# A change to a kernel

A Trainium2 kernel in raw Bass. Each change is traced through the code before it is run; then its result is given, and at the end why.

## The inputs

From the reference program:

~~~python
D_MODEL = 1024
BATCH = 1
SEQ = 256
DEPTH = 1
PLE_DIM = 256
D_FF = 2816
FFN_RES_WEIGHT = 0.5
NORM_EPS = 1e-6
Q_BLOCK = 128
MLA_HEADS = 8
MLA_NOPE = 64
MLA_ROPE = 32
MLA_QK = MLA_NOPE + MLA_ROPE
MLA_V = 64
Q_LORA = 384
KV_LORA = 256
ROPE_BASE = 10000.0
SB_HEADS = 8
SB_HEAD_DIM = 64
SB_WIDTH = SB_HEADS * SB_HEAD_DIM
MLA_WIDTH = MLA_HEADS * MLA_V
COL_CQ = Q_LORA
COL_CKV = KV_LORA
COL_KROPE = MLA_ROPE
COL_SB = 3 * SB_WIDTH
COL_GATES = 2 * D_MODEL
IN_COLS = COL_CQ + COL_CKV + COL_KROPE + COL_SB + COL_GATES
SPLITS = list(np.cumsum([COL_CQ, COL_CKV, COL_KROPE, COL_SB])[:])
CHUNK = 64
EPS = 1e-6
N_HEADS = 16
N_KV_HEADS = 4
HEAD_DIM = 64
ROPE_DIM = HEAD_DIM // 4
ROPE_THETA = 500000.0
IDX_HEADS = 8
IDX_DIM = 64
TOPK_MAX = 256
SSD_D_INNER = 2 * D_MODEL
SSD_HEAD_DIM = 64
SSD_HEADS = SSD_D_INNER // SSD_HEAD_DIM
SSD_GROUPS = 4
SSD_STATE = 128
SSD_CONV = 4
SSD_XBC = SSD_D_INNER + 2 * SSD_GROUPS * SSD_STATE
N_EXPERT_GROUPS = 4
EXPERTS_PER_GROUP = 8
def setup_inputs(seed=0):
    out = dict(first_inputs(seed))
    for name, value in second_inputs(seed + 1).items():
        if name != "x":
            out[name + "_2"] = value
    return out
def setup_inputs(seed=0):
    import zlib
    import numpy as np
    out = dict(_drawn_inputs(seed))
    spreads = {}
    factors = {'ffn1_norm': 2.852,
     'mix_norm': 2.894,
     'q_latent_norm': 5.7,
     'kv_latent_norm': 4.305,
     'q_head_norm': 6.384,
     'k_head_norm': 5.091,
     'ffn2_norm': 3.634,
     'ple_norm': 45.32,
     'q_norm_2': 41.453,
     'k_norm_2': 45.699,
     'idx_k_norm_2': 15.123,
     'conv_b_2': 3.037,
     'ssd_norm_2': 26.608,
     'b_route_group_2': 31.72,
     'b_route_expert_2': 32.536,
     'd_skip_2': 2.889,
     'ffn_norm_2': 8.0}
    for name, (base, spread) in spreads.items():
        noise = np.random.default_rng([zlib.crc32(name.encode()), seed]).standard_normal(out[name].shape)
        drawn = base * np.exp(spread * noise) if base else spread * noise
        out[name] = __import__('jax').numpy.asarray(drawn.astype(out[name].dtype))
    for name, factor in factors.items():
        out[name] = (out[name] * factor).astype(out[name].dtype)
    return out
~~~

## The kernel

This version passes the check below. Parts that the changes do not touch are left out, as marked.

~~~python
from contextlib import ExitStack
import numpy as np
import concourse.bass as bass
from concourse import mybir
ALU = mybir.AluOpType
ACT = mybir.ActivationFunctionType
F32 = mybir.dt.float32
F32R = mybir.dt.float32r
I32 = mybir.dt.int32
AX = mybir.AxisListType.X
P = 128
T = 256
NT = T // P
D = 1024
# ... lines 15 to 19 left out
MH, NOPE, QK = 8, 64, 96
SBW = 512
H2, KVH2, HD = 16, 4, 64
IH = 8
TOPK = 64
KCHUNK = 64
DI, SH, SP, SG, SN = 2048, 32, 64, 4, 128
# ... lines 27 to 45 left out
SLAB = 2048
# ... lines 47 to 89 left out
    def add(name, w, lo, hi, kc=KD, k0=0):
# ... lines 91 to 93 left out
    for j, nm in enumerate(("sq", "sk", "sv")):
# ... lines 95 to 103 left out
        for nm, w in (("mla", "w_branch_mla"), ("sbr", "w_branch_sb")):
# ... lines 105 to 116 left out
    for nm, lo, hi in (("k", C2_K, C2_V), ("v", C2_V, C2_IQ), ("iq0", C2_IQ, C2_IQ + 256), ("iq1", C2_IQ + 256, C2_IK)):
# ... lines 118 to 145 left out
def laid_out(inputs):
    at = {name: np.asarray(inputs[name]) for name in _INS}
    cols = lambda v: v.reshape(-1, P).T
    out = {"const": constants(), "x": at["x"], "p": at["p"],
           "positions": np.ascontiguousarray(at["positions"].reshape(NT, P).T),
           "gains": np.ascontiguousarray(np.hstack([cols(at[name]) for name, _ in GAINS])),
           "rows": np.hstack([at[name].reshape(1, -1) for name, _ in ROWS])}
# ... lines 153 to 158 left out
    for nm in ("ffn1", "ffn2"):
        w = at[nm + "_w_in"][0].reshape(D, 2, NF, 256)
        out[nm + "_in"] = by_partition(np.transpose(w, (2, 1, 0, 3)))
        out[nm + "_out"] = by_partition(at[nm + "_w_out"][0].reshape(NF, 256, D))
# ... lines 163 to 166 left out
def two_blocks(nc, a, out):
    with ExitStack() as ctx:
        def sb(name, shape, dt=F32, scope=ctx):
            return scope.enter_context(nc.sbuf_tensor("sb_" + name, shape, dt))
        bank = [ctx.enter_context(nc.psum_tensor(f"bank{i}", [P, 512], F32)) for i in range(8)]
        sems = {}
        norms = ("n1", "n2", "n3", "n4", "n5", "n6")
        ffns = (("ffn1", NF), ("ffn2", NF), ("moe", NE))
        heads = ("hq", "hk", "ik", "k2", "q2")
        turned = ("hq", "hk", "iq", "ik", "k2", "q2")
        attn = (("mla", MH), ("dsa", H2))
        shared = [[("norm_" + k, [(nm + "_" + k, c if nm == "n1" or k not in ("hi", "lo") else NT * c) for nm in norms]) for k, c in
                   (("ss", NT), ("tr", KD // 2), ("hi", KD), ("r", NT), ("xn", NT), ("lo", KD))],
                  [("tile", [("t_x2", 1), ("t_x4", 1), ("t_x5", 1)])],
                  [("ffn_" + k, [(nm + "_" + k, n) for nm, n in ffns]) for k in ("silu", "mul", "h", "hh")],
                  [("ffn_x", [("ffn1_x", 4), ("ffn2_x", 4)]), ("ffn_acc", [("ffn1_acc", 3), ("ffn2_acc", 3)])],
                  [("head_" + k, [(nm + "_" + k, c) for nm in heads]) for k, c in (("sq", NT), ("red", NT), ("r", 1), ("scaled", 2))],
                  [("head_turn", [(nm + "_turn", 6) for nm in turned])],
# ... lines 185 to 188 left out
                  [("gate_sig", [("gsig", 4), ("g2sig", 4)]),
                   ("q_tr", [("qt_tr", 4), ("qt2_tr", 4)]), ("q_out", [("qt_ev", 4), ("qt2_ev", 4)]),
                   ("k_tr", [("kt_tr", 4), ("kt2_tr", 2)]), ("k_out", [("kt_ev", 4), ("kt2_ev", 2)]),
                   ("resid", [("x2", 4), ("x4", 4), ("x5", 4)]),
                   ("act_out", [("lat_ev", 3), ("sqk_ev", 4), ("sv_ev", 2), ("q_ev", 4), ("kv_ev", 8), ("gate_ev", 8),
                                ("pp_ev", 4), ("b2_ev", 10)]),
# ... lines 195 to 207 left out
        def S(name):
            sem = place.get(name, (name, 0))[0]
            if sem not in sems:
                sems[sem] = ctx.enter_context(nc.semaphore(sem))
            return sems[sem]
        def reach(name, count):
            base = place.get(name, (name, 0))[1]
            return S(name), count + base if base else count
# ... lines 216 to 237 left out
        aw = sb("aw", [P, 6, 384])
# ... lines 239 to 244 left out
        ident = const("ident")
        stat_at = {}
        def stat(name, n):
            if name not in stat_at:
                stat_at[name] = sum(v[1] for v in stat_at.values())
                stat_at[name] = (stat_at[name], n)
            at, _ = stat_at[name]
            assert at + n <= 320
            return st[:, at:at + n]
# ... lines 254 to 275 left out
        with ExitStack() as p2:
# ... lines 277 to 280 left out
            ssm = sb("ssm", [P, 10, SH], F32, p2)
            with ExitStack() as pa:
                QT2 = sb("QT2", [P, H2 // 2, T], F32, pa)
                KT2 = sb("KT2", [P, KVH2, T], F32, pa)
                IQT = sb("IQT", [P, IH // 2, T], F32, pa)
                IKT = sb("IKT", [P, T], F32, pa)
# ... lines 287 to 291 left out
            with ExitStack() as pa:
                IQ = sb("IQ", [P, NT, IH, HD], F32, pa)
                K2 = sb("K2", [P, NT, KVH2, HD], F32, pa)
                K2d = sb("K2d", [P, NT, KVH2, 2, HD], F32, pa)
                IKd = sb("IKd", [P, NT, 2, HD], F32, pa)
                IKW = sb("IKW", [P, NT, HD + IH], F32, pa)
# ... lines 298 to 323 left out
        Q2 = xn[:, :, :].rearrange("p t (h d) -> p t h d", d=HD)
# ... lines 325 to 328 left out
        Q1 = xn[:, :, 0:MH * QK].rearrange("p t (h d) -> p t h d", d=QK)
# ... lines 330 to 354 left out
        H = SLAB // 2
# ... lines 356 to 388 left out
        def load(sp, i, q=None, src=None):
            kc, ncol = (src.shape[1], src.shape[2]) if src is not None else slabs[i][1:]
            src = slabs[i][0] if src is None else src
            for h, (lo, hi) in enumerate(parts(kc)):
                if i >= NSLOT or q is not None:
                    n = h + 1 if q is not None or part_cols(i) == part_cols(i - NSLOT) else 2
                    sp.wait_ge(*reach("lo_done", 2 * (i - NSLOT) + n + (0 if q is None else q * 6)))
# ... lines 396 to 431 left out
        def hi_upto(name, k=0):
            n = min((slab_of[name] if isinstance(name, str) else name) + k + NSLOT, len(slabs))
            while nxt["hi"] < n:
                i = nxt["hi"]
                if moe <= i < over:
                    expert_hi(i, 0)
                    expert_hi(i, 1)
                else:
                    split_hi(i)
                nxt["hi"] += 1
        def lo_upto(name, k=0):
            n = min((slab_of[name] if isinstance(name, str) else name) + k + NSLOT, len(slabs))
            while nxt["lo"] < n:
                i = nxt["lo"]
                if moe <= i < over:
                    expert_lo(i, 0)
                    expert_lo(i, 1)
                else:
                    split_lo(i)
                nxt["lo"] += 1
# ... lines 452 to 454 left out
        def claim(b, sem, count):
            if owner[b] is not None:
                pe.wait_ge(*reach(owner[b][0], owner[b][1]))
            owner[b] = (sem, count)
# ... lines 459 to 506 left out
        def act_square(nm, t, ready=None):
            if ready is not None:
                act.wait_ge(*reach(*ready))
            act.activation(xn[:, t], X[:, t], ACT.Square, accum_out=stat("norm", 4)[:, t:t + 1]).then_inc(S(nm + "_ss"), 1)
        def act_turned(nm, t, gain, chunks=range(KD)):
            for c in chunks:
# ... lines 513 to 515 left out
                act.activation(Uh[:, c, tile_cols(t)], turn_out(nm, t, c), ACT.Copy, scale=gcol(gain, c)).then_inc(S(nm + "_hi"), 1)
        def dve_scaled(nm, t):
            dve.wait_ge(*reach(nm + "_r", t + 1))
            dve.tensor_scalar(xn[:, t], X[:, t], stat("norm", 4)[:, 2 + t:3 + t], None, ALU.mult).then_inc(S(nm + "_xn"), 1)
        def dve_turned(nm, t, gain, chunks=range(KD)):
# ... lines 521 to 603 left out
        def pe_ffn(nm, n):
# ... lines 605 to 616 left out
            def down(i, g, q=None, last=False):
                hh_, hl_ = (hh, hl) if not last else (hh_last, hl_last)
                pe.wait_ge(*reach("lo_done", 2 * (g + 1 + (0 if q is None else 3 * q))))
# ... lines 620 to 640 left out
        def act_ffn(nm, n, in_last=None):
# ... lines 642 to 660 left out
        def dve_ffn(nm, n, in_last=None):
# ... lines 662 to 969 left out
        def dve_experts(b, n, e0, s0):
            def low_out(s):
                for half in range(2):
                    dve.wait_ge(*reach("y_hi", 2 * s + half + 1))
                    c = slice(half * 512, (half + 1) * 512)
# ... lines 975 to 997 left out
        def pool_experts(n, s0):
# ... lines 999 to 1005 left out
                pool.wait_ge(*reach("x_add", 4 * s0))
                add(s0 - 1)
            else:
# ... lines 1009 to 1024 stand in the diff
            pool_rsqrt(stat(nm, NT * H), stat(nm, NT * H), d, nm + "_r")
        def dve_head_rsqrt(nm, buf, H, d):
            dve.wait_ge(*reach(nm + "_r", 1))
            r = stat(nm, NT * H).rearrange("p (t h) -> p t h", t=NT).unsqueeze(3).to_broadcast([P, NT, H, d])
            dve.tensor_tensor(buf, buf, r, ALU.mult).then_inc(S(nm + "_scaled"), 1)
        def dve_head_gain(nm, buf, H, d, gain):
            g = pb(gain).unsqueeze(1).unsqueeze(1).to_broadcast([P, NT, H, d])
            dve.wait_ge(*reach(nm + "_scaled", 1))
            dve.tensor_tensor(buf, buf, g, ALU.mult).then_inc(S(nm + "_scaled"), 1)
            dve.wait_ge(*reach(nm + "_scaled", 2))
        def dve_head_scale(nm, buf, H, d, gain):
            dve_head_rsqrt(nm, buf, H, d)
            dve_head_gain(nm, buf, H, d, gain)
        def dve_rope(nm, buf, H, lo, half, cos, sin):
            n = NT * H * half
            m = [scr[:, k * 256:k * 256 + n].rearrange("p (t h d) -> p t h d", t=NT, h=H) for k in range(4)]
            x1, x2 = buf[:, :, :, lo:lo + half], buf[:, :, :, lo + half:lo + 2 * half]
            c = cos.unsqueeze(2).to_broadcast([P, NT, H, half])
            s_ = sin.unsqueeze(2).to_broadcast([P, NT, H, half])
            for k, (x, f) in enumerate(((x1, c), (x2, s_), (x2, c), (x1, s_))):
                dve.tensor_tensor(m[k], x, f, ALU.mult).then_inc(S(nm + "_turn"), 1)
            dve.wait_ge(*reach(nm + "_turn", 4))
            dve.tensor_tensor(x1, m[0], m[1], ALU.subtract).then_inc(S(nm + "_turn"), 1)
            dve.tensor_tensor(x2, m[2], m[3], ALU.add).then_inc(S(nm + "_turn"), 1)
        def pe_attention(nm, H, qt, kt, v, ready, beside):
            for i in range(-1, H + 3):
                if i + 1 < H:
# ... lines 1052 to 1076 left out
        def dve_attention(nm, H, bias, scale, outh, outl, beside):
            mx, nmx, sm, rs = (stat(f"att_{k}", 32) for k in range(4))
            for i in range(H + 5):
                if i < H:
# ... lines 1081 to 1083 left out
                    for t, (lo, hi) in enumerate(((0, P), (P, 3 * P))):
                        dve.tensor_tensor_reduce(out=aw[:, i % 3, lo:hi], in0=bank[i % 2][:, lo:hi], in1=bias[:, lo:hi],
                                                 scale=1.0, scalar=-3e38, op0=ALU.add, op1=ALU.max,
# ... lines 1087 to 1090 left out
                if 1 <= i < H + 1:
# ... lines 1092 to 1095 left out
                    for t, (lo, hi) in enumerate(((0, P), (P, 3 * P))):
                        dve.tensor_scalar(aw[:, h % 3, lo:hi], aw[:, h % 3, lo:hi], rs[:, 2 * h + t:2 * h + t + 1], None,
# ... lines 1098 to 1104 left out
        def act_attention(nm, H, scale, outh, beside):
            nmx, sm = stat("att_1", 32), stat("att_2", 32)
            for i in range(H + 5):
                if i < H:
                    act.wait_ge(*reach(nm + "_nm", i + 1))
                    for t, (lo, hi) in enumerate(((0, P), (P, 3 * P))):
                        act.activation(aw[:, i % 3, lo:hi], aw[:, i % 3, lo:hi], ACT.Exp, bias=nmx[:, 2 * i + t:2 * i + t + 1],
                                       scale=scale, accum_out=sm[:, 2 * i + t:2 * i + t + 1]).then_inc(S(nm + "_exp"), 1)
                if 2 <= i < H + 2:
# ... lines 1114 to 1117 left out
                    act.activation(aw[:, 3 + h % 2, :], bank[3 + h % 2][:, 0:3 * P], ACT.Copy).then_inc(S(nm + "_ptc"), 1)
# ... lines 1119 to 1123 left out
        gate_bank = (6, 7, 6, 7, 2, 7, 2, 7)
        gate_half_at = {0: (0, 0), 1: (0, 1), 2: (1, 0), 3: (1, 1), 5: (2, 0), 7: (2, 1)}
        gate_seen = {2: 0, 4: 1, 8: 2}
# ... lines 1127 to 1138 stand in the diff
        def rt(name, n):
            if name not in rt_at:
                rt_at[name] = sum(v[1] for v in rt_at.values()), n
            at, _ = rt_at[name]
            assert at + n <= 3 * 384
            return awf[:, at:at + n]
# ... lines 1145 to 1213 left out
        def _(_e):
# ... lines 1215 to 1222 left out
            for c in range(KD):
                act.wait_ge(*reach("n1_tr", c // 2 + 1))
                act.activation(Uh[:, c], bank[4 + c // 2][:, c % 2 * T:(c % 2 + 1) * T], ACT.Copy,
                               scale=gcol("ffn1_norm", c)).then_inc(S("n1_hi"), 1)
# ... lines 1227 to 1229 left out
            act.dma_start(PB[:, :], a["rows"][0].partition_broadcast(P)).then_inc(S("ld_pb"), 16)
# ... lines 1231 to 1247 left out
            for t in range(NT):
                act.activation(xn[:, t, 0:QL], CQ[:, t, 0:QL], ACT.Square, accum_out=stat("lat", 4)[:, t:t + 1]).then_inc(S("lat_ss"), 1)
                act.activation(xn[:, t, QL:QL + KVL], CQ[:, t, QL:QL + KVL], ACT.Square,
                               accum_out=stat("lat", 4)[:, 2 + t:3 + t]).then_inc(S("lat_ss"), 1)
            for j, (nm, dst) in enumerate((("sq", sqT), ("sk", skT))):
                for i in range(2):
                    hi_upto(f"{nm}{i}")
                    used(act, f"{nm}{i}")
                    act.activation(dst[:, 2 * i:2 * i + 2].rearrange("p c n -> p (c n)"), bank[3 + 2 * j + i][:, :], ACT.Copy,
                                   scale=0.125 if nm == "sq" else 1.0).then_inc(S("sqk_ev"), 1)
# ... lines 1258 to 1262 left out
            for c in range(5):
                act.wait_ge(*reach("lt_tr", c // 2 + 1))
                gain = gcol("q_latent_norm", c) if c < 3 else gcol("kv_latent_norm", c - 3)
                act.activation(Lh[:, c], bank[1 + c // 2][:, c % 2 * T:(c % 2 + 1) * T], ACT.Copy, scale=gain).then_inc(S("lt_hi"), 1)
            for i in range(2):
                hi_upto(f"qup{i}")
                used(act, f"qup{i}")
                for t in range(NT):
                    act.activation(Q1[:, t, 4 * i:4 * i + 4].rearrange("p h d -> p (h d)"), bank[4 + 2 * i + t if i == 0 else t][:, 0:384],
                                   ACT.Copy).then_inc(S("q_ev"), 1)
            hi_upto("kvup")
# ... lines 1274 to 1279 left out
            act.wait_ge(*reach("q_ev", 4))
# ... lines 1281 to 1285 left out
            hi_upto("gate0")
            for i in range(8 + 6):
                if i < 8:
# ... lines 1289 to 1291 left out
                    act.activation(aw[:, i % 2], bank[i % 4][:, 0:384], ACT.Abs).then_inc(S("sb_l"), 1)
                    act.wait_ge(*reach("sb_l", 3 * i + 1))
                    act.activation(aw[:, i % 2], aw[:, i % 2], ACT.Exp, scale=-1.0).then_inc(S("sb_l"), 1)
                    act.wait_ge(*reach("sb_l", 3 * i + 2))
                    act.activation(aw[:, i % 2], aw[:, i % 2], ACT.Ln, bias=1.0).then_inc(S("sb_l"), 1)
                h = i - 3
                if 0 <= h < 8:
# ... lines 1299 to 1305 stand in the diff
                if i in gate_seen:
                    gate_out(gate_seen[i])
                    hi_upto(f"gate{gate_seen[i] + 1}")
                if i == 10:
                    for j in range(4):
                        act.wait_ge(*reach("qt_tr", j + 1))
                        act.activation(QT1[:, 2 * j:2 * j + 2].rearrange("p h n -> p (h n)"), bank[qt_bank[j]][0:QK, :],
# ... lines 1313 to 1317 left out
            def gates_seen(i):
                if i % 2 == 0 and 0 <= i < 10:
                    g = 3 + i // 2
                    gate_out(g)
                    hi_upto(f"gate{g + 1}" if g < 7 else "mla0")
            act_attention("mla", MH, QK ** -0.5, OMh, gates_seen)
            act.dma_start(aw[:, 0:2, 0:PLE], a["p"][0, 0].rearrange("(t p) n -> p t n", p=P)).then_inc(S("ld_p"), 16)
            act.preload_act_table(ACT.Sigmoid)
# ... lines 1326 to 1329 left out
            for q in range(4):
                hi_upto(f"sbr{q // 2}")
# ... lines 1332 to 1346 left out
            act.preload_act_table(ACT.Silu)
            act_ffn("ffn2", NF)
            act.preload_act_table(ACT.Sigmoid)
# ... lines 1350 to 1360 left out
            hi_upto("pgate1")
            ple_gate(0)
            ple_gate(1)
            hi_upto("pgate2")
            ple_gate(2)
            act_square("n5", 0, ("x4", 3))
            hi_upto("pgate3")
# ... lines 1368 to 1375 left out
            outs += [("k", 4, K2[:].rearrange("p t h d -> p t (h d)"), 256), ("v", 5, V2[:], 256),
                     ("iq0", 6, IQ[:, :, 0:4].rearrange("p t h d -> p t (h d)"), 256),
                     ("iq1", 7, IQ[:, :, 4:8].rearrange("p t h d -> p t (h d)"), 256),
                     ("ik_dt", 0, IKW[:], HD + IH), ("ik_dt", 0, ssm[:, 0:2], SH)]
            for nm, b, dst, n in outs:
# ... lines 1381 to 1390 stand in the diff
            act.activation(ssm[:, 2:4], ssm[:, 2:4], ACT.Exp, scale=-1.0).then_inc(S("dt_l"), 1)
            act.wait_ge(*reach("dt_l", 2))
            act.activation(ssm[:, 2:4], ssm[:, 2:4], ACT.Ln, bias=1.0).then_inc(S("dt_l"), 1)
            act.activation(ssm[:, 8], pb("a_log_2"), ACT.Exp).then_inc(S("dt_l"), 1)
            def gate2_out(g):
                hi_upto(f"g{g}")
                used(act, f"g{g}")
                dst = (G2a if g < 4 else G2)[:, 2 * g:2 * g + 2]
                act.activation(dst.rearrange("p c n -> p (c n)"), bank[gate2_bank[g]][:, :],
                               ACT.Copy).then_inc(S("g2_ev"), 1)
            def conv_copy(j):
                hi_upto(f"xbc{j}")
                used(act, f"xbc{j}")
                if j >= 2:
                    act.wait_ge(*reach("conv", 6 * (j - 1)))
                act.activation(sgh[:, j % 2], bank[xbc_bank(j)][:, :], ACT.Copy).then_inc(S("xb_ev"), 1)
            def conv_first(j):
                act.wait_ge(*reach("xb_ev", 3 * j + 1))
                for c in range(2):
# ... lines 1410 to 1429 stand in the diff
                conv_copy(j)
                conv_first(j)
                if j >= 2:
                    gate2_out(j - 2)
            nmx, sm = stat("att_1", 32), stat("att_2", 32)
            def dsa_exp(h):
                act.wait_ge(*reach("dsa_nm", h + 1))
                for t, (lo, hi) in enumerate(((0, P), (P, 3 * P))):
                    act.activation(aw[:, dsa_slot(h), lo:hi], aw[:, dsa_slot(h), lo:hi], ACT.Exp, bias=nmx[:, 2 * h + t:2 * h + t + 1],
                                   scale=HD ** -0.5, accum_out=sm[:, 2 * h + t:2 * h + t + 1]).then_inc(S("dsa_exp"), 1)
            def dsa_turned(h):
# ... lines 1441 to 1443 left out
                act.activation(aw[:, 3 + h % 2, :], bank[3 + h % 2][:, 0:3 * P], ACT.Copy).then_inc(S("dsa_ptc"), 1)
# ... lines 1445 to 1447 left out
            for q in range(H2 // 2 + 1):
# ... lines 1449 to 1452 left out
                if q < H2 // 2:
# ... lines 1454 to 1457 left out
                    dsa_turned(2 * q - 1)
                    conv_first(3 + q)
                hi_upto(f"xbc{4 + q}" if q < H2 // 2 else "g2")
# ... lines 1461 to 1482 stand in the diff
                used(act, nm)
                dst = BA[:, 2 * u:2 * u + 2] if u < 4 else G2[:, 2 * u:2 * u + 2]
                act.activation(dst.rearrange("p c n -> p (c n)"), bank[7][:, :], ACT.Copy).then_inc(S("side_ev"), 1)
            for u in range(8):
                if u < 6:
                    hi_upto(f"wa{u}" if u < 4 else f"g{u}")
                for k in range(2):
                    n = 2 * u + k
                    act.wait_ge(*reach("seg", n + 1))
                    act.activation(EM(n), EM(n), ACT.Exp).then_inc(S("seg_e"), 1)
# ... lines 1493 to 1497 left out
            act.preload_act_table(ACT.Silu)
            for c in range(8):
                hi_upto(f"z{c}")
# ... lines 1501 to 1506 left out
                if c % 2:
                    act.wait_ge(*reach("yz", c + 1))
                    for t in range(NT):
                        act.wait_ge(*reach("yg_ss", 2 * (c // 2) + t)) if c > 1 or t else act.wait_ge(*reach("seg_m", 16))
                        act.activation(awf[:, 0:512], XS[:, t, c // 2 * 512:c // 2 * 512 + 512], ACT.Square,
                                       accum_out=stat("yg", 8)[:, 4 * t + c // 2:4 * t + c // 2 + 1]).then_inc(S("yg_ss"), 1)
            gate2_out(6)
            gate2_out(7)
            for j in range(8):
                act.wait_ge(*reach("yt_tr", j + 1))
                for c in range(2):
                    act.activation(YTh[:, 2 * j + c], bank[j % 4][:, c * T:(c + 1) * T], ACT.Copy,
                                   scale=gcol("ssd_norm_2", 2 * j + c)).then_inc(S("yt_hi"), 1)
# ... lines 1520 to 1541 left out
            act.activation(rt("gexp", 8), rt("gexp", 8), ACT.Exp).then_inc(S("r_e"), 1)
            for c in range(KD):
                act.wait_ge(*reach("su_mm", c + 1))
                act.activation(SUh[:, c].rearrange("p g n -> p (g n)"), bank[su_bank[c]][:, :], ACT.Copy,
                               scale=gcol("ffn_norm_2", c)).then_inc(S("su_hi"), 1)
            act.wait_ge(*reach("r_d", 1))
            act.activation(rt("d", 2), rt("d", 2), ACT.Exp).then_inc(S("r_e"), 1)
# ... lines 1549 to 1560 left out
            with act.If(flag != 0):
# ... lines 1562 to 1564 left out
                for c in range(KD):
                    act.wait_ge(*reach("su_mm", KD + c // 4 + 1))
                    act.activation(SUh[:, c, 0], bank[4 + c // 4][:, c % 4 * P:(c % 4 + 1) * P], ACT.Copy,
                                   scale=gcol("ffn_norm_2", c)).then_inc(S("su_hi"), 1)
# ... lines 1569 to 1572 left out
        def _(_e):
# ... lines 1574 to 1674 left out
            for j in range(4):
                dve.wait_ge(*reach("kt_tr", j + 1))
                dve.tensor_copy(KT1[:, 2 * j:2 * j + 2].rearrange("p h n -> p (h n)"), bank[kt_bank[j]][0:QK, :]).then_inc(S("kt_ev"), 1)
# ... lines 1678 to 1704 left out
            def add_and_turn(names, tile_done, done, nm, gain):
# ... lines 1706 to 1708 left out
                lo_upto(names[2])
# ... lines 1710 to 1732 left out
            lo_upto("pgate1")
            ple_add(0)
            ple_add(1)
            lo_upto("pgate2")
            ple_add(2)
            dve_scaled("n5", 0)
            dve_turned("n5", 0, "attn_norm_2", range(0, 4))
            ple_add(3)
            dve_turned("n5", 0, "attn_norm_2", range(4, KD))
# ... lines 1742 to 1784 stand in the diff
                    if h:
                        dve.wait_ge(*reach("ix_a", 2 * h - 1 + t))
                    else:
                        dve.wait_ge(*reach("iws", 1))
                    acc = const("admit") if h == 0 else SCO
                    dve.scalar_tensor_tensor(SCO[:, lo:hi], aw[:, h % 3, lo:hi], iws[:, t, h:h + 1], acc[:, lo:hi], ALU.mult,
                                             ALU.add).then_inc(S("ix_a"), 1)
            def conv(j):
                for s_ in range(1, TAPS):
                    for c in range(2):
                        ch = 2 * j + c
                        dve.wait_ge(*reach("xb_ev", 3 * j + 3))
                        if s_ > 1:
                            dve.wait_ge(*reach("conv", 6 * j + 2 * (s_ - 2) + c + 1))
                        dve.scalar_tensor_tensor(XC[:, ch, s_:T], sgh[:, j % 2, c * T:(c + 1) * T - s_],
                                                 gcol("conv_w_2", (TAPS - 1 - s_) * NX + ch), XC[:, ch, s_:T], ALU.mult,
                                                 ALU.add).then_inc(S("conv"), 1)
            top8 = stat("top8", 16)
            dve.wait_ge(*reach("ix_a", 2 * IH))
            for r in range(TOPK // 8):
                for t, (lo, hi) in enumerate(((0, P), (P, 3 * P))):
                    if r:
                        dve.wait_ge(*reach("topk_taken", 2 * r - 1 + t))
                    dve.max(top8[:, 8 * t:8 * t + 8], SCO[:, lo:hi]).then_inc(S("topk_max"), 1)
# ... lines 1809 to 1822 stand in the diff
                if h >= 4:
                    dve.wait_ge(*reach("dsa_pt", h - 3))
                for t, (lo, hi) in enumerate(((0, P), (P, 3 * P))):
                    dve.tensor_tensor_reduce(out=aw[:, dsa_slot(h), lo:hi], in0=bank[h % 3][:, lo:hi], in1=SELB[:, lo:hi],
                                             scale=1.0, scalar=-3e38, op0=ALU.add, op1=ALU.max,
                                             accum_out=mx[:, 2 * h + t:2 * h + t + 1]).then_inc(S("dsa_mx"), 1)
                dve.wait_ge(*reach("dsa_mx", 2 * h + 2))
                dve.tensor_scalar(nmx[:, 2 * h:2 * h + 2], mx[:, 2 * h:2 * h + 2], -HD ** -0.5, None,
# ... lines 1831 to 1837 left out
            for q in range(H2 // 2 + 1):
                if q < H2 // 2:
                    dsa_max(2 * q)
                    dsa_max(2 * q + 1)
                if q >= 2:
                    dsa_out_lo(q - 2)
# ... lines 1844 to 1855 stand in the diff
            dve.tensor_tensor(ssm[:, 7], ssm[:, 6], ssm[:, 4], ALU.subtract).then_inc(S("acs"), 1)
            for t in range(NT):
                dve.wait_ge(*reach("cb_mm", t + 1))
                dve.tensor_tensor(CBM[:, t], bank[(6, 7)[t]].rearrange("p (g n) -> p g n", g=SG),
# ... lines 1860 to 1865 stand in the diff
                    if u < 6:
                        lo_upto(f"wa{u}" if u < 4 else f"g{u}")
                    for k in range(2):
# ... lines 1869 to 1873 left out
                        for h in range(4):
                            hc = slice(h * P, (h + 1) * P)
                            last = dve.tensor_scalar(EM(n)[:, hc], bank[n % 4][:, hc], ssm[:, 4 + t, h0 + h:h0 + h + 1], 0.0,
                                                     ALU.subtract, ALU.min)
                        last.then_inc(S("seg"), 1)
                    for k in range(2):
# ... lines 1880 to 1883 left out
                        dve.tensor_tensor(e3, e3, CBM[:, t, g].unsqueeze(1).to_broadcast([P, 4, P]), ALU.mult).then_inc(S("seg_m"), 1)
                if u >= 1:
# ... lines 1886 to 1891 left out
                    if t:
# ... lines 1893 to 1895 left out
                        dve.tensor_tensor(sgh[:, 0].rearrange("p (h n) -> p h n", h=8), bank[6].rearrange("p (h n) -> p h n", h=8),
                                          ssm[:, 9, 8 * g:8 * g + 8].unsqueeze(2).to_broadcast([P, 8, 64]), ALU.mult).then_inc(S("yo"), 1)
# ... lines 1898 to 1909 left out
            for g in range(SG):
                for t in range(NT):
                    v = XS[:, t, g * 512:(g + 1) * 512]
                    dve.tensor_scalar(v, v, stat("yg", 8)[:, 4 * t + g:4 * t + g + 1], None, ALU.mult).then_inc(S("yn"), 1)
# ... lines 1914 to 2036 left out
        def _(_e):
# ... lines 2038 to 2044 left out
            pool.tensor_copy(K1[:, :, :, NOPE:QK], CQ[:, :, QL + KVL:C1_SQ].unsqueeze(2).to_broadcast([P, NT, MH, ROPE])).then_inc(S("krope"), 1)
            pool.wait_ge(*reach("lat_ss", 4))
            for k, n in enumerate((QL, KVL)):
                v = stat("lat", 4)[:, 2 * k:2 * k + 2]
                pool_rsqrt(v, v, n, "lat_r")
            for i in range(8):
                pool.wait_ge(*reach("sb_sp", i + 1))
                pool.tensor_tensor(aw[:, 2 + i % 2], aw[:, 2 + i % 2], const("earlier"), ALU.mult).then_inc(S("sb_spm"), 1)
                if i in (1, 3):
                    pool_head_rsqrt(("hq", "hk")[i // 2], MH, QK)
            pool_norm("n3")
# ... lines 2056 to 2064 stand in the diff
                    pool.tensor_scalar(aw[:, dsa_slot(h), lo:hi], aw[:, dsa_slot(h), lo:hi], stat("att_3", 32)[:, 2 * h + t:2 * h + t + 1], None,
                                       ALU.mult).then_inc(S("dsa_pn"), 1)
            per_head = lambda v: v.unsqueeze(2).to_broadcast([P, 8, SP])
            for u in range(8):
                t, g = divmod(u, 4)
                hs = slice(8 * g, 8 * g + 8)
# ... lines 2071 to 2075 left out
                pool.tensor_tensor(Xd[:, u % 2].rearrange("p (h d) -> p h d", h=8), x3, per_head(ssm[:, t, hs]), ALU.mult).then_inc(S("xd"), 1)
                if t == 0:
                    if u:
                        pool.wait_ge(*reach("st_mm", u))
                    pool.tensor_tensor(Xe[:].rearrange("p (h d) -> p h d", h=8), x3, per_head(ssm[:, 7, hs]), ALU.mult).then_inc(S("xe"), 1)
# ... lines 2081 to 2086 left out
            pool_rsqrt(stat("yg", 8), stat("yg", 8), DI // SG, "yg_r")
            pool_norm("n6")
            for h in range(2):
                c = slice(h * H, (h + 1) * H)
# ... lines 2091 to 2100 left out
        def _(_e):
# ... lines 2102 to 2171 left out
            for i in range(8 + 4):
                if i < 8:
                    claim(i % 4, "sb_m", i + 1)
                    rows, c = slice(64 * (i % 2), 64 * (i % 2) + 64), i // 2
# ... lines 2176 to 2241 left out
            for t in range(NT):
                for i in range(2):
                    if t == 0:
                        claim(i, "b2_ev", i + 1)
# ... lines 2246 to 2250 left out
            for n, (nm, b) in enumerate((("q0", 0), ("q1", 1), ("q2", 2), ("q3", 3), ("k", 4), ("v", 5), ("iq0", 6), ("iq1", 7),
                                         ("ik_dt", 0))):
# ... lines 2253 to 2255 left out
                claim(b, "b2_ev", n + 1 if n < 8 else 10)
                by_token(s_, b, Uh, Ul, KD, slabs[s_][2]).then_inc(S("slab_used"), 1)
            def xbc(j):
                s_ = need(f"xbc{j}")
                claim(xbc_bank(j), "xb_ev", 3 * j + 1)
                by_feature(s_, xbc_bank(j), Uh, Ul, KD, 256).then_inc(S("slab_used"), 1)
            def pairs(nm, src, n, banks, done, tr):
                for j in range(n // 2):
                    claim(banks[j], done, j + 1)
                    for c in range(2):
                        for t in range(NT):
                            last = pe.transpose(bank[banks[j]][:, c * T + t * P:c * T + (t + 1) * P], src(t, 2 * j + c), ident)
# ... lines 2268 to 2292 stand in the diff
                s_ = need(f"g{g}")
                claim(gate2_bank[g], "g2_ev", g + 1)
                by_feature(s_, gate2_bank[g], Uh, Ul, KD, 256).then_inc(S("slab_used"), 1)
            gate2(0)
            gate2(1)
            pe.wait_ge(*reach("qt2_ev", 4))
            pe.wait_ge(*reach("kt2_ev", 2))
            half = lambda h: slice(64 * (h % 2), 64 * (h % 2) + 64)
            def dsa_scores(n):
                claim(n % 3, "dsa_mx", 2 * n + 2)
                b, q_, k_ = bank[n % 3], QT2[half(n), n // 2], KT2[half(n), n // 4]
                pe.matmul(b[:, 0:P], q_[:, 0:P], k_[:, 0:P], start=True, stop=True, skip_group_check=True)
                pe.matmul(b[:, P:3 * P], q_[:, P:T], k_, start=False, stop=True, skip_group_check=True).then_inc(S("dsa_s"), 1)
            def dsa_turn(h):
                claim(3 + h % 2, "dsa_ptc", h + 1)
                pe.wait_ge(*reach("dsa_pn", 2 * h + 2))
                for k in range(3):
                    last = pe.transpose(bank[3 + h % 2][:, k * P:(k + 1) * P], aw[:, dsa_slot(h), k * P:(k + 1) * P], ident)
                last.then_inc(S("dsa_pt"), 1)
            def dsa_values(h):
# ... lines 2313 to 2316 left out
                o, f = bank[b][half(h), 0:T], slice(h // 4 * HD, (h // 4 + 1) * HD)
                pe.matmul(o, V2[:, 0, f], aw[:, 3 + h % 2, 0:T], start=True, stop=False, skip_group_check=True)
                pe.matmul(o[:, P:T], V2[:, 1, f], aw[:, 3 + h % 2, T:3 * P], start=False, stop=True,
                          skip_group_check=True).then_inc(S("dsa_av"), 1)
            for q in range(H2 // 2 + 1):
                if q < H2 // 2:
# ... lines 2323 to 2335 left out
            pe.wait_ge(*reach("dt_d", 2))
# ... lines 2337 to 2498 left out
~~~

## The check

Each version is built for the chip and then run in the instruction-level simulator with its race detector on. The run must end, and the outputs must be finite and agree with the reference within bounds. A version can fail by a data race, a semaphore race, a deadlock, NaN or inf, wrong values, a read of memory that it has not written, or a refusal by the build. The simulator fills memory that was never written with NaN and refuses most reads of bytes that still belong to an earlier tile.

## Change 1, to the kernel above

~~~diff
--- before.py
+++ after.py
@@ -1009,16 +1009,23 @@
                 with pool.Fori(0, n) as s:
                     add(s)
         scr = sgh[:, :, :].rearrange("p a n -> p (a n)")
+        awf = aw[:, :].rearrange("p a n -> p (a n)")
+        def square_place(nm, t, n):
+            if nm == "q2":
+                return awf[:, t * n:(t + 1) * n]
+            if nm == "ik":
+                return awf[:, NT * D + t * n:NT * D + (t + 1) * n]
+            return scr[:, t * n:(t + 1) * n] if nm == "k2" else scr[:, 0:n]
         def act_head_squares(nm, buf, H, d, after, tiles=range(NT)):
             for t in tiles:
-                if t or after:
+                if after is not None:
                     w = (nm + "_red", t) if t else after
                     act.wait_ge(*reach(w[0], w[1]))
-                act.activation(scr[:, 0:H * d], buf[:, t].rearrange("p h d -> p (h d)"), ACT.Square).then_inc(S(nm + "_sq"), 1)
+                act.activation(square_place(nm, t, H * d), buf[:, t].rearrange("p h d -> p (h d)"), ACT.Square).then_inc(S(nm + "_sq"), 1)
         def dve_head_sums(nm, H, d, tiles=range(NT)):
             for t in tiles:
                 dve.wait_ge(*reach(nm + "_sq", t + 1))
-                dve.tensor_reduce(stat(nm, 2 * H)[:, t * H:(t + 1) * H], scr[:, 0:H * d].rearrange("p (h d) -> p h d", d=d),
+                dve.tensor_reduce(stat(nm, 2 * H)[:, t * H:(t + 1) * H], square_place(nm, t, H * d).rearrange("p (h d) -> p h d", d=d),
                                   AX, ALU.add).then_inc(S(nm + "_red"), 1)
         def pool_head_rsqrt(nm, H, d):
             pool.wait_ge(*reach(nm + "_red", NT))
@@ -1127,12 +1134,12 @@
         qt_bank, kt_bank = (0, 1, 6, 7), (2, 3, 0, 1)
         pg_bank = (0, 1, 4, 5)
         gate2_bank = (7, 4, 7, 0, None, None, 6, 7)
+        iqt_bank, ikt_bank, ix_bank, kt2_bank, qt2_bank = (0, 1), 3, (4, 5, 6, 7), (6, 7), (0, 1, 4, 5)
         su_bank = (4, 5, 6, 7, 1, 3, 6, 7)
         def dsa_slot(h):
             return (0, 1, 2, 5)[h % 4]
         def xbc_bank(j):
             return (2, 3, 5, 6)[j] if j < 4 else 7
-        awf = aw[:, :].rearrange("p a n -> p (a n)")
         def EM(n):
             return awf[:, n % 4 * 512:(n % 4 + 1) * 512]
         rt_at = {}
@@ -1299,7 +1306,7 @@
                     act.wait_ge(*reach("sb_m", h + 1))
                     act.activation(aw[:, 4 + h % 2], aw[:, 4 + h % 2], ACT.Exp).then_inc(S("sb_a"), 1)
                 if i < 2:
-                    act_head_squares("hq", Q1, MH, QK, None, (i,))
+                    act_head_squares("hq", Q1, MH, QK, ("q_ev", 4), (i,))
                 elif i < 4:
                     act.wait_ge(*reach("krope", 1))
                     act_head_squares("hk", K1[:], MH, QK, ("hq_red", 2), (i - 2,))
@@ -1381,10 +1388,15 @@
                 hi_upto(nm)
                 used(act, nm)
                 act.activation(dst, tok(b, n, HD + IH if n == SH else 0), ACT.Copy).then_inc(S("b2_ev"), 1)
-            act.wait_ge(*reach("b2_ev", 9))
-            act_head_squares("ik", IKW[:, :, 0:HD].unsqueeze(2), 1, HD, None)
-            act_head_squares("k2", K2[:], KVH2, HD, ("ik_red", 2))
-            act_head_squares("q2", Q2, H2, HD, ("k2_red", 2))
+                if nm == "q3":
+                    act.wait_ge(*reach("b2_ev", 4))
+                    act_head_squares("q2", Q2, H2, HD, None)
+                elif nm == "k":
+                    act.wait_ge(*reach("b2_ev", 5))
+                    act_head_squares("k2", K2[:], KVH2, HD, None)
+                elif n == HD + IH:
+                    act.wait_ge(*reach("b2_ev", 9))
+                    act_head_squares("ik", IKW[:, :, 0:HD].unsqueeze(2), 1, HD, None)
             act.wait_ge(*reach("dt_x", 1))
             act.activation(ssm[:, 2:4], ssm[:, 0:2], ACT.Abs).then_inc(S("dt_l"), 1)
             act.wait_ge(*reach("dt_l", 1))
@@ -1410,20 +1422,20 @@
                     ch = 2 * j + c
                     act.activation(XC[:, ch], sgh[:, j % 2, c * T:(c + 1) * T], ACT.Identity, bias=gcol("conv_b_2", ch),
                                    scale=gcol("conv_w_2", (TAPS - 1) * NX + ch)).then_inc(S("xb_ev"), 1)
-            hi_upto("xbc1")
+            hi_upto("xbc0")
             for i in range(2):
                 act.wait_ge(*reach("iqt_tr", i + 1))
-                act.activation(IQT[:, 2 * i:2 * i + 2].rearrange("p c n -> p (c n)"), bank[4 + i][:, :], ACT.Copy).then_inc(S("iqt_ev"), 1)
-            hi_upto("xbc2")
-            for i in range(4):
-                act.wait_ge(*reach("qt2_tr", i + 1))
-                act.activation(QT2[:, 2 * i:2 * i + 2].rearrange("p c n -> p (c n)"), bank[(1, 4, 5, 6)[i]][:, :],
-                               ACT.Copy).then_inc(S("qt2_ev"), 1)
+                act.activation(IQT[:, 2 * i:2 * i + 2].rearrange("p c n -> p (c n)"), bank[iqt_bank[i]][:, :], ACT.Copy).then_inc(S("iqt_ev"), 1)
             for h in range(IH):
                 act.wait_ge(*reach("ix_s", h + 1))
                 if h >= 3:
                     act.wait_ge(*reach("ix_a", 2 * (h - 2)))
-                act.activation(aw[:, h % 3], bank[(7, 0, 1, 4)[h % 4]][:, 0:384], ACT.Relu, scale=HD ** -0.5).then_inc(S("ix_r"), 1)
+                act.activation(aw[:, h % 3], bank[ix_bank[h % 4]][:, 0:384], ACT.Relu, scale=HD ** -0.5).then_inc(S("ix_r"), 1)
+            hi_upto("xbc1")
+            for i in range(4):
+                act.wait_ge(*reach("qt2_tr", i + 1))
+                act.activation(QT2[:, 2 * i:2 * i + 2].rearrange("p c n -> p (c n)"), bank[qt2_bank[i]][:, :],
+                               ACT.Copy).then_inc(S("qt2_ev"), 1)
             for j in range(4):
                 if j == 2:
                     hi_upto("xbc3")
@@ -1461,22 +1473,23 @@
             gate2_out(2)
             dsa_out(H2 // 2 - 1)
             hi_upto("g3")
-            gate2_out(3)
             act.preload_act_table(ACT.Silu)
             act.wait_ge(*reach("conv", 6 * (NX // 2)))
             for q in (4, 5, 0, 1, 2, 3):
                 v = XC[:, 4 * q:4 * q + 4].rearrange("p c n -> p (c n)")
                 act.activation(v, v, ACT.Silu).then_inc(S("xc"), 1)
-            act.preload_act_table(ACT.Exp)
-            hi_upto("wa0")
+                if q == 0:
+                    gate2_out(3)
             for j in range(8):
                 act.wait_ge(*reach("xs_tr", j + 1))
                 act.activation(XS[:, :, j * 256:(j + 1) * 256], tok(j % 4, 256), ACT.Copy).then_inc(S("xs_ev"), 1)
             act.wait_ge(*reach("bt_tr", 1))
             act.activation(BTM[:].rearrange("p g n -> p (g n)"), bank[4][:, :], ACT.Copy).then_inc(S("bt_ev"), 1)
+            act.preload_act_table(ACT.Exp)
             act.wait_ge(*reach("acs", 2))
             act.activation(ssm[:, 7], ssm[:, 7], ACT.Exp).then_inc(S("ee"), 1)
             act.activation(ssm[:, 9], ssm[:, 5], ACT.Exp).then_inc(S("ee"), 1)
+            hi_upto("wa0")
             def side_out(u):
                 nm = f"wa{u}" if u < 4 else f"g{u}"
                 hi_upto(nm)
@@ -1742,43 +1755,41 @@
             lo_upto("pgate3")
             dve_scaled("n5", 1)
             dve_turned("n5", 1, "attn_norm_2")
-            lo_upto("ik_dt")
-            dve.wait_ge(*reach("b2_ev", 10))
             cos2, sin2 = (const(n).rearrange("p (t d) -> p t d", t=NT) for n in ("cos2", "sin2"))
             ik4 = IKW[:, :, 0:HD].unsqueeze(2)
             R2 = HD // 4 // 2
+            lo_upto("q3")
+            dve_head_sums("q2", H2, HD)
+            lo_upto("k")
+            dve_head_sums("k2", KVH2, HD)
+            dve_head_rsqrt("q2", Q2, H2, HD)
+            lo_upto("v")
+            dve_head_gain("q2", Q2, H2, HD, "q_norm_2")
+            lo_upto("iq0")
+            dve_rope("q2", Q2, H2, 0, R2, cos2, sin2)
+            lo_upto("iq1")
+            dve_head_scale("k2", K2[:], KVH2, HD, "k_norm_2")
+            dve.wait_ge(*reach("q2_turn", 6))
+            dve_rope("k2", K2[:], KVH2, 0, R2, cos2, sin2)
+            dve.wait_ge(*reach("k2_turn", 6))
+            dve.tensor_copy(K2d[:].rearrange("p t h a d -> p (t h) a d"),
+                            K2[:].rearrange("p t h d -> p (t h) d").unsqueeze(2).to_broadcast([P, NT * KVH2, 2, HD])).then_inc(S("k2d"), 1)
+            lo_upto("ik_dt")
+            dve.wait_ge(*reach("b2_ev", 8))
+            dve_rope("iq", IQ[:], IH, 0, R2, cos2, sin2)
+            dve.wait_ge(*reach("b2_ev", 10))
             dve_head_sums("ik", 1, HD)
-            dve_head_sums("k2", KVH2, HD)
-            dve_head_sums("q2", H2, HD)
             iws = stat("iws", NT * IH).rearrange("p (t h) -> p t h", t=NT)
             dve.tensor_scalar(iws, IKW[:, :, HD:], IH ** -0.5, None, ALU.mult).then_inc(S("iws"), 1)
             dve.tensor_tensor(ssm[:, 0:2], ssm[:, 0:2], pb("dt_bias_2").unsqueeze(1).to_broadcast([P, NT, SH]), ALU.add).then_inc(S("dt_x"), 1)
-            dve.wait_ge(*reach("q2_red", 2))
-            dve_rope("iq", IQ[:], IH, 0, R2, cos2, sin2)
             dve_head_scale("ik", ik4, 1, HD, "idx_k_norm_2")
             dve.wait_ge(*reach("iq_turn", 6))
             dve_rope("ik", ik4, 1, 0, R2, cos2, sin2)
             dve.wait_ge(*reach("ik_turn", 6))
             dve.tensor_copy(IKd[:], IKW[:, :, 0:HD].unsqueeze(2).to_broadcast([P, NT, 2, HD])).then_inc(S("ikd"), 1)
-            dve_head_scale("k2", K2[:], KVH2, HD, "k_norm_2")
-            dve_rope("k2", K2[:], KVH2, 0, R2, cos2, sin2)
-            dve.wait_ge(*reach("k2_turn", 6))
-            dve.tensor_copy(K2d[:].rearrange("p t h a d -> p (t h) a d"),
-                            K2[:].rearrange("p t h d -> p (t h) d").unsqueeze(2).to_broadcast([P, NT * KVH2, 2, HD])).then_inc(S("k2d"), 1)
-            lo_upto("ik_dt", 1)
-            dve_head_scale("q2", Q2, H2, HD, "q_norm_2")
-            dve_rope("q2", Q2, H2, 0, R2, cos2, sin2)
-            dve.wait_ge(*reach("dt_l", 4))
-            dve.scalar_tensor_tensor(ssm[:, 0:2], ssm[:, 0:2], 0.0, ssm[:, 2:4], ALU.max, ALU.add).then_inc(S("dt_d"), 1)
-            dve.wait_ge(*reach("dt_d", 1))
-            dve.scalar_tensor_tensor(ssm[:, 2:4], ssm[:, 0:2], -1.0, ssm[:, 8:9].to_broadcast([P, NT, SH]), ALU.mult,
-                                     ALU.mult).then_inc(S("dt_d"), 1)
-            lo_upto("xbc1")
+            lo_upto("xbc0")
             dve.wait_ge(*reach("ikt_tr", 1))
-            dve.tensor_copy(IKT[:], bank[6][:, 0:T]).then_inc(S("ikt_ev"), 1)
-            for i in range(2):
-                dve.wait_ge(*reach("kt2_tr", i + 1))
-                dve.tensor_copy(KT2[:, 2 * i:2 * i + 2].rearrange("p c n -> p (c n)"), bank[(7, 0)[i]][:, :]).then_inc(S("kt2_ev"), 1)
+            dve.tensor_copy(IKT[:], bank[ikt_bank][:, 0:T]).then_inc(S("ikt_ev"), 1)
             for h in range(IH):
                 dve.wait_ge(*reach("ix_r", h + 1))
                 for t, (lo, hi) in enumerate(((0, P), (P, 3 * P))):
@@ -1809,14 +1820,23 @@
                 for t, (lo, hi) in enumerate(((0, P), (P, 3 * P))):
                     dve.wait_ge(*reach("topk_max", 2 * r + 1 + t))
                     dve.match_replace(SCO[:, lo:hi], top8[:, 8 * t:8 * t + 8], SCO[:, lo:hi], TAKEN).then_inc(S("topk_taken"), 1)
+                if r == 0:
+                    for i in range(2):
+                        dve.wait_ge(*reach("kt2_tr", i + 1))
+                        dve.tensor_copy(KT2[:, 2 * i:2 * i + 2].rearrange("p c n -> p (c n)"), bank[kt2_bank[i]][:, :]).then_inc(S("kt2_ev"), 1)
+                elif r == 1:
+                    dve.wait_ge(*reach("dt_l", 4))
+                    dve.scalar_tensor_tensor(ssm[:, 0:2], ssm[:, 0:2], 0.0, ssm[:, 2:4], ALU.max, ALU.add).then_inc(S("dt_d"), 1)
+                    dve.wait_ge(*reach("dt_d", 1))
+                    dve.scalar_tensor_tensor(ssm[:, 2:4], ssm[:, 0:2], -1.0, ssm[:, 8:9].to_broadcast([P, NT, SH]), ALU.mult,
+                                             ALU.mult).then_inc(S("dt_d"), 1)
                 if r % 2 == 0:
-                    if r:
-                        conv(r // 2 - 1)
-                    lo_upto(("xbc2", "xbc3", "g0", "g1")[r // 2])
+                    if r >= 4:
+                        conv(r // 2 - 2)
+                    lo_upto(("xbc1", "xbc2", "xbc3", "g0")[r // 2])
             dve.wait_ge(*reach("topk_taken", 2 * (TOPK // 8)))
             dve.tensor_scalar(SELB[:], SCO, TAKEN / 2, LOW, ALU.is_gt, ALU.mult).then_inc(S("selb"), 1)
             dve.wait_ge(*reach("selb", 1))
-            conv(3)
             mx, nmx, sm, rs = (stat(f"att_{k}", 32) for k in range(4))
             def dsa_max(h):
                 dve.wait_ge(*reach("dsa_s", h + 1))
@@ -1844,12 +1864,14 @@
                 if q < H2 // 2:
                     dsa_sum(2 * q)
                     dsa_sum(2 * q + 1)
-                if q:
+                if q == 0:
+                    conv(2)
+                    conv(3)
+                else:
                     conv(3 + q)
                 lo_upto(f"xbc{4 + q}" if q < H2 // 2 else "g2")
             dsa_out_lo(H2 // 2 - 1)
             lo_upto("g3")
-            lo_upto("wa0")
             dve.wait_ge(*reach("acs_mm", 1))
             dve.tensor_copy(ssm[:, 4:7].rearrange("p a h -> p (a h)"), bank[5][:, 0:3 * SH]).then_inc(S("acs"), 1)
             dve.wait_ge(*reach("acs", 1))
@@ -1860,6 +1882,7 @@
                                   const("upto").unsqueeze(1).to_broadcast([P, SG, P]), ALU.mult).then_inc(S("cbm"), 1)
             dve.wait_ge(*reach("ee", 1))
             dve.tensor_tensor(ssm[:, 7], ssm[:, 7], ssm[:, 0], ALU.mult).then_inc(S("fe"), 1)
+            lo_upto("wa0")
             for u in range(9):
                 if u < 8:
                     t, g = divmod(u, 4)
@@ -2056,9 +2079,9 @@
             pool_ffn("ffn2", NF)
             pool_norm("n4")
             pool_norm("n5")
+            pool_head_rsqrt("q2", H2, HD)
+            pool_head_rsqrt("k2", KVH2, HD)
             pool_head_rsqrt("ik", 1, HD)
-            pool_head_rsqrt("k2", KVH2, HD)
-            pool_head_rsqrt("q2", H2, HD)
             for h in range(H2):
                 pool.wait_ge(*reach("dsa_rs", h + 1))
                 for t, (lo, hi) in enumerate(((0, P), (P, 3 * P))):
@@ -2268,25 +2291,25 @@
                     last.then_inc(S(tr), 1)
             xbc(0)
             pe.wait_ge(*reach("iq_turn", 6))
-            pairs("iq", lambda t, c: IQ[:, t, 2 * c:2 * c + 2].rearrange("p h d -> p (h d)"), 4, (4, 5), "iqt_ev", "iqt_tr")
+            pairs("iq", lambda t, c: IQ[:, t, 2 * c:2 * c + 2].rearrange("p h d -> p (h d)"), 4, iqt_bank, "iqt_ev", "iqt_tr")
             pe.wait_ge(*reach("ikd", 1))
-            claim(6, "ikt_ev", 1)
+            claim(ikt_bank, "ikt_ev", 1)
             for t in range(NT):
-                last = pe.transpose(bank[6][:, t * P:(t + 1) * P], IKd[:, t].rearrange("p a d -> p (a d)"), ident)
+                last = pe.transpose(bank[ikt_bank][:, t * P:(t + 1) * P], IKd[:, t].rearrange("p a d -> p (a d)"), ident)
             last.then_inc(S("ikt_tr"), 1)
-            pe.wait_ge(*reach("k2d", 1))
-            pairs("k", lambda t, c: K2d[:, t, c].rearrange("p a d -> p (a d)"), 4, (7, 0), "kt2_ev", "kt2_tr")
-            xbc(1)
-            pe.wait_ge(*reach("q2_turn", 6))
-            pairs("q", lambda t, c: Q2[:, t, 2 * c:2 * c + 2].rearrange("p h d -> p (h d)"), 8, (1, 4, 5, 6), "qt2_ev", "qt2_tr")
             pe.wait_ge(*reach("iqt_ev", 2))
             pe.wait_ge(*reach("ikt_ev", 1))
             for h in range(IH):
-                b, rows = (7, 0, 1, 4)[h % 4], slice(64 * (h % 2), 64 * (h % 2) + 64)
+                b, rows = ix_bank[h % 4], slice(64 * (h % 2), 64 * (h % 2) + 64)
                 claim(b, "ix_r", h + 1)
                 q_, k_ = IQT[rows, h // 2], IKT[rows, :]
                 pe.matmul(bank[b][:, 0:P], q_[:, 0:P], k_[:, 0:P], start=True, stop=True, skip_group_check=True)
                 pe.matmul(bank[b][:, P:3 * P], q_[:, P:T], k_, start=False, stop=True, skip_group_check=True).then_inc(S("ix_s"), 1)
+            pe.wait_ge(*reach("q2_turn", 6))
+            pe.wait_ge(*reach("k2d", 1))
+            pairs("q", lambda t, c: Q2[:, t, 2 * c:2 * c + 2].rearrange("p h d -> p (h d)"), 8, qt2_bank, "qt2_ev", "qt2_tr")
+            pairs("k", lambda t, c: K2d[:, t, c].rearrange("p a d -> p (a d)"), 4, kt2_bank, "kt2_ev", "kt2_tr")
+            xbc(1)
             xbc(2)
             xbc(3)
             def gate2(g):
~~~

### Trace

1. Hunks in order.
 - 1009: new `square_place`; `awf` moves up; the `act_head_squares` test becomes `after is not None`.
 - 1127: bank tuples `iqt_bank`, `ikt_bank`, `ix_bank`, `kt2_bank`, `qt2_bank`.
 - 1299: "hq" now passes ("q_ev", 4).
 - 1381: squares are issued inside the eviction loop, in the order q2, k2, ik.
 - 1410: `hi_upto` calls move; IQT, relu and QT2 evictions use new banks and order.
 - 1461: `gate2_out(3)`, the Exp table preload and `hi_upto("wa0")` move.
 - 1742: the DVE sequence becomes q2, k2, iq, ik (sums, rsqrt, gain, rope).
 - 1809: KT2 copies and dt ops move into the top-k loop; conv calls shift.
 - 1844 and 1860: conv(2) and conv(3) move to q == 0; `lo_upto("wa0")` moves.
 - 2056: Pool rsqrt order becomes q2, k2, ik.
 - 2268: PE transposes and index scores are reordered over the new banks.

2. `square_place` bounds. `aw` is [P, 6, 384], so `awf` has 2304 columns. q2 takes 0:1024 and 1024:2048; ik takes 2048:2112 and 2112:2176. Both fit. k2 takes scr 0:256 and 256:512, and hq and hk keep 0:768 as before. Is tile 1 of q2 unprotected now that `after` is None? The two tiles have separate columns, so no wait on `_red` is needed. Bounds close.

3. Who read `aw` before the q2 squares? ACT loads it with `aw[:, 0:2, 0:PLE]`, and the readers of that load lie in left-out lines. ACT reaches the squares after `used(act, nm)` for q3, which needs PE to have multiplied `Uh`/`Ul` of n5. The DVE issues `dve_scaled("n5", ...)` after the `ple_add` calls it follows. Nothing printed contradicts the ordering.

4. The "hq" hunk. For tile 0 the wait is q_ev 4, which `act.wait_ge(*reach("q_ev", 4))` already made. For tile 1 the wait is ("hq_red", 1), unchanged. "hk" passes ("hq_red", 2), as it did. Closed.

5. Eviction-loop squares. `n == HD + IH` is 72, which only the first ik_dt entry has, since the others are 256 or SH = 32. It is eviction 9, matching `reach("b2_ev", 9)`. The q3 and k waits of 4 and 5 match evictions 4 and 5. ACT thus increments, in order, q2_sq twice, k2_sq twice, ik_sq twice.

6. Which semaphore do those increments hit? `S(name)` looks in `place`, and the printed `shared` table has `("head_" + k, [(nm + "_" + k, c) for nm in heads])` for sq (NT), red (NT), r (1) and scaled (2). The tuple is `heads = ("hq", "hk", "ik", "k2", "q2")`. `reach` adds a base: `return S(name), count + base`. The lines that fill `place` are left out, but a shared counter waited on absolutely needs a base equal to what earlier members add. In the old program order, hq, hk, ik, k2, q2, the listed counts give those bases. No hunk edits `heads` or `turned`.
   - head_sq and head_red: hq 0, hk 2, ik 4, k2 6, q2 8.
   - head_r: hq 0, hk 1, ik 2, k2 3, q2 4.
   - head_turn: hq 0, hk 6, iq 12, ik 18, k2 24, q2 30.

7. Do the new waits fit the new issue order? After hq and hk, head_sq stands at 4. The q2 squares bring 5 and 6, the k2 squares 7 and 8, the ik squares 9 and 10. The first new DVE wait, `dve.wait_ge(*reach(nm + "_sq", t + 1))` with nm = "q2", t = 0, asks for 8 + 1 = 9. It is met only by the first ik square, after ACT has evicted k, v, iq0, iq1 and ik_dt. Those need low halves that the DVE splits with `lo_upto("k")` and later, behind this wait, except as far as `lo_upto("q3")` reaches ahead. NSLOT is left out, so a stop here depends on its size.

8. Suppose NSLOT is large enough for ACT to reach the ik squares. Then head_sq reaches 10 and the DVE passes its q2 waits (9, 10) and its k2 waits (7, 8). The four reduces take head_red from 4 to 8. Next comes `dve_head_rsqrt("q2", ...)`, which waits `reach("q2_r", 1)` = 4 + 1 = 5 on head_r.

9. Who raises head_r to 5? Only Pool, in `pool_head_rsqrt`. It has raised 2, for hq and hk. Its next call is `pool_head_rsqrt("q2", H2, HD)`, which opens with `pool.wait_ge(*reach(nm + "_red", NT))` = 8 + 2 = 10 on head_red. head_red stands at 8. The two missing increments are `dve_head_sums("ik", 1, HD)`, which stands behind the q2 rsqrt in DVE program order. Pool waits for the DVE and the DVE waits for Pool, so the cycle holds for any NSLOT. Even a Pool pass would bring head_r only to 3, short of 5.

10. Would the order have worked before? Old DVE sums ran ik (4 to 6), k2 (6 to 8), q2 (8 to 10), and Pool waited 6, 8, 10 in that order. So it closes there; the reorder of all three engines without the table breaks it. head_turn has the same mismatch: q2's rope would wait for 30 + 4 = 34 with 12 reached before it. That is never reached.

11. Remaining places, briefly.
   - Banks: IQT uses 0 and 1, IKT 3, index scores 4 to 7, QT2 0, 1, 4, 5, KT2 6 and 7. Evictions name the same tuples, and `claim` carries the previous owner's release, so bank 6 for KT2 waits on ix_r. They agree.
   - scr: the k2 squares are reduced before the q2 rope overwrites scr columns 0:1024. The rope follows waits on q2_scaled, incremented by a later DVE op. The k2 rope waits for q2_turn 6. These close apart from the bases.
   - Top-k: the KT2 copy at r = 0 needs kt2_tr, whose banks 6 and 7 are released by ix_r. conv(0) and conv(1) at r = 4 and 6 release `conv_copy(2)` and `conv_copy(3)`, and conv(2) and conv(3) at q = 0 precede conv(4). No further cycle shows.
   - The moved ACT preload keeps Exp before `acs`, and the Silu preload stays before its use.

12. Does a race come earlier than the stop? head_sq is raised by ACT alone and head_red by the DVE alone, and the misplaced waits are too late, not too early, for q2. Too-early waits, such as ik_sq's 5, stand behind the stopped q2 rsqrt. The certain fault is the DVE–Pool cycle on head_red and head_r, possibly preceded by a DVE–ACT–PE cycle on head_sq if NSLOT is small. Both are the same kind of failure. Forecast: the kernel stops in a deadlock at the q2 head norm.

Verdict before the run: it deadlocks (chance of passing: 3 in 100).

### Result

The version deadlocked.

~~~text
DeadlockException: Deadlock detected!
simulate(): machine quiescent with 28 timeline(s) still parked — deadlock:
  core 0 I-1962: parked on SemWait { wait: SyncWait { sync_type: semaphore, id: 110, ant_name: Some("slab_used"), wait_mode: sem_ge_imm, wait_value: Some(107), wait_reg: None }, receive_overhead_ns: 8 }
  core 0 I-386: parked on SemWait { wait: SyncWait { sync_type: semaphore, id: 109, ant_name: Some("lo_done"), wait_mode: sem_ge_imm, wait_value: Some(213), wait_reg: None }, receive_overhead_ns: 0 }
  core 0 I-4304: parked on SemWait { wait: SyncWait { sync_type: semaphore, id: 135, ant_name: Some("head_sq"), wait_mode: sem_ge_imm, wait_value: Some(9), wait_reg: None }, receive_overhead_ns: 7 }
[cut]
~~~

## Trying a fix

Step 7 already found this: `head_sq` at 9 is `reach("q2_sq", 1)`, base 8 plus 1. `slab_used` 107 and `lo_done` 213 are likely ACT and a load held behind that stopped DVE; the message is cut. Step 6 names the unedited `heads` and `turned`, both repaired here.

~~~diff
--- before.py
+++ after.py
@@ -173,6 +173,6 @@
         norms = ("n1", "n2", "n3", "n4", "n5", "n6")
         ffns = (("ffn1", NF), ("ffn2", NF), ("moe", NE))
-        heads = ("hq", "hk", "ik", "k2", "q2")
-        turned = ("hq", "hk", "iq", "ik", "k2", "q2")
+        heads = ("hq", "hk", "q2", "k2", "ik")
+        turned = ("hq", "hk", "q2", "k2", "iq", "ik")
         attn = (("mla", MH), ("dsa", H2))
         shared = [[("norm_" + k, [(nm + "_" + k, c if nm == "n1" or k not in ("hi", "lo") else NT * c) for nm in norms]) for k, c in
~~~

The new bases follow issue order: `head_sq` and `head_red` give q2 4, k2 6, ik 8; `head_r` gives 2, 3, 4; `head_turn` gives q2 12, k2 18, iq 24, ik 30. ACT, DVE and Pool all keep that order, so both cycles close. No new semaphore or space is needed. The remaining risk is a fault hidden so far: another shared counter in left-out lines, or an unordered reuse of `scr` or `aw` after the reordering. Chance of passing: 80 in 100.

The patched version passed the check.

The run confirms the order in both tables. It passed, with no race and no second stop over `scr`, `aw` or a left-out counter; the patched version was not run on a chip. The patch cures the fault: waits now count their own increments, no wait is added and the change's order stays. Which engines stood at `slab_used` and `lo_done` was a guess at left-out lines. The `turned` line was not tested alone.

## Why change 1 failed

A member of a shared semaphore waits for its own count plus what the members listed before it add, so the list has to follow the order in which the engines issue them. The order comes from `heads` and `turned`. In the kernel before the change, ik, k2, q2 were squared, summed and scaled in table order, and iq, ik, k2, q2 were turned in table order. By the code a chip would hang too, since the wait value is one that nothing still able to run produces; not run.

The trace in hindsight. Steps 6 and 7 decided it: base 8, and a first DVE wait that only an ik square meets.

Step 12 ranks the wrong stop first: "The certain fault is the DVE–Pool cycle on head_red and head_r". The run stopped earlier, at the `head_sq` wait, which step 12 called only possible. The Pool cycle of steps 8 and 9 follows from the code, but was not reached. The last sentence of step 9 is false: had Pool passed its q2 wait of 10 on `head_red`, its k2 and ik waits (8 and 6) would have been met as well, and `head_r` would have reached 5, not only 3.

The result settles step 7's doubt: the look-ahead was too small for ACT to reach the ik squares. Steps 6 and 7 rested on the left-out filling of `place` and on NSLOT; the failing run bears out the base. The patched version has neither the Pool cycle nor the `head_turn` mismatch of step 10, as both tables are reordered.

To carry over. When a change reorders phases that share one counting semaphore through per-name bases, check that the table giving the bases lists the names in the new issue order, and recount each first wait against the increments made before it.
